# A change to a kernel

A Trainium2 kernel in Tile for eight cores. Each change is traced through the code before it is run; then its result is given, and at the end why.

## The inputs

From the reference program:

~~~python
D_MODEL = 1024
BATCH = 1
SEQ = 256
DEPTH = 2
CHUNK = 64
WINDOW = 128
WINDOW_CHUNKS = WINDOW // CHUNK
EPS = 1e-6
NEG_INF = -1e30
N_Q_HEADS = 8
N_KV_HEADS = 2
HEAD_DIM = 64
ATTN_WIDTH = N_Q_HEADS * HEAD_DIM
KV_WIDTH = N_KV_HEADS * HEAD_DIM
GLA_HEADS = 4
GLA_WIDTH = D_MODEL - ATTN_WIDTH
GLA_HEAD_V = GLA_WIDTH // GLA_HEADS
GLA_KEY_WIDTH = GLA_WIDTH // 2
GLA_HEAD_K = GLA_KEY_WIDTH // GLA_HEADS
GATE_RANK = 16
GATE_TAU = 16.0
D_FF = 2816
IN_COLS = ATTN_WIDTH + 2 * KV_WIDTH + 2 * GLA_KEY_WIDTH + GLA_WIDTH + GATE_RANK + GLA_WIDTH
kernel_name = "hymba_swa_sink_gla_macaron"
_drawn_inputs = setup_float32
def setup_float32(seed: int = 0) -> dict:
    key = jax.random.key(0)
    ks = jax.random.split(key, 24)
    nrm = lambda k, shape, scale: jax.random.normal(k, shape, jnp.float32) * scale
    gain = lambda k, shape: 1.0 + 0.02 * jax.random.normal(k, shape, jnp.float32)
    L, D, F = DEPTH, D_MODEL, D_FF
    return {
        "x": jax.random.normal(ks[0], (BATCH, SEQ, D), jnp.float32),
        "ffn1_norm": gain(ks[1], (L, D)),
        "ffn1_w_gate": nrm(ks[2], (L, D, F), D ** -0.5),
        "ffn1_w_up": nrm(ks[3], (L, D, F), D ** -0.5),
        "ffn1_w_down": nrm(ks[4], (L, F, D), F ** -0.5),
        "mix_norm": gain(ks[5], (L, D)),
        "w_in": nrm(ks[6], (L, D, IN_COLS), D ** -0.5),
        "attn_sinks": nrm(ks[7], (L, N_Q_HEADS), 0.5),
        "attn_out_norm": gain(ks[8], (L, ATTN_WIDTH)),
        "gla_gate_up": nrm(ks[9], (L, GATE_RANK, GLA_KEY_WIDTH), GATE_RANK ** -0.5),
        "gla_gate_bias": nrm(ks[10], (L, GLA_KEY_WIDTH), 0.1),
        "gla_out_norm": gain(ks[11], (L, GLA_HEAD_V)),
        "w_out": nrm(ks[12], (L, D, D), D ** -0.5),
        "ffn2_norm": gain(ks[13], (L, D)),
        "ffn2_w_gate": nrm(ks[14], (L, D, F), D ** -0.5),
        "ffn2_w_up": nrm(ks[15], (L, D, F), D ** -0.5),
        "ffn2_w_down": nrm(ks[16], (L, F, D), F ** -0.5),
        "final_norm": gain(ks[17], (D,)),
    }
def setup_float32(seed=0):
    import zlib
    import numpy as np
    out = dict(_drawn_inputs(seed))
    spreads = {}
    factors = {'ffn1_norm': 3.634,
     'attn_out_norm': 13.384,
     'gla_gate_bias': 2.728,
     'gla_out_norm': 20.429,
     'ffn2_norm': 6.114,
     'final_norm': 8.248,
     'attn_sinks': 4.845}
    for name, (base, spread) in spreads.items():
        noise = np.random.default_rng([zlib.crc32(name.encode()), seed]).standard_normal(out[name].shape)
        drawn = base * np.exp(spread * noise) if base else spread * noise
        out[name] = __import__('jax').numpy.asarray(drawn.astype(out[name].dtype))
    for name, factor in factors.items():
        out[name] = (out[name] * factor).astype(out[name].dtype)
    return out
def setup_inputs():
    return {k: jnp.asarray(v).astype(jnp.bfloat16) for k, v in setup_float32(0).items()}
~~~

## The kernel

This version passes the check below. Lines that stand in the diff are not repeated here, as marked.

~~~python
import ml_dtypes
import numpy as np
import concourse.bass as bass
from concourse import mybir
A = mybir.AluOpType
F = mybir.ActivationFunctionType
BF = mybir.dt.bfloat16
F32 = mybir.dt.float32
AX = mybir.AxisListType.X
ALL = ("core_a", "core_b", "hbm")
EPS = 1e-6
L, D, S, FF, T = 2, 1024, 256, 2816, 128
FC = FF // 8
WIN = 3
GROUPS = [list(range(8))]
LN1P_C = (0.99962038, -0.48664306, 0.25462221, -0.07473615)
def input_shard_spec():
    return {
        "ffn1_w_gate": (None, None, ALL),
        "ffn1_w_up": (None, None, ALL),
        "ffn1_w_down": (None, ALL, None),
        "ffn2_w_gate": (None, None, ALL),
        "ffn2_w_up": (None, None, ALL),
        "ffn2_w_down": (None, ALL, None),
        "mix_norm": (None, ALL),
        "ffn2_norm": (None, ALL),
        "final_norm": (ALL,),
        "attn_sinks": (None, ALL),
        "attn_out_norm": (None, ALL),
        "gla_gate_up": (None, None, ("core_a", "core_b")),
        "gla_gate_bias": (None, ("core_a", "core_b")),
        "gla_out_norm": (None, ("hbm",)),
    }
def _bias_table():
    q = np.arange(256)[:, None]
    k = np.arange(256)[None, :]
    valid = (k // 64 == q // 64) | (k // 64 == q // 64 - 1)
    out = np.zeros((8, 128, 384), np.float32)
    for h in range(8):
        b = np.where(valid, -(2.0 ** -(h + 1)) * np.abs(q - k) * 8.0, -8e30)
        out[h, :, 0:128] = b[0:128, 0:128]
        out[h, :, 128:384] = b[128:256, :]
    return out.astype(ml_dtypes.bfloat16)
def kernel(tc, ins, outs):
    nc = tc.nc
    x_in = ins["x"].rearrange("b s d -> (b s) d")
    out = outs[0].rearrange("b s d -> (b s) d")
    idx = np.arange(128)
    same = (idx[:, None] // 64) == (idx[None, :] // 64)
    tri = ((idx[:, None] <= idx[None, :]) & same)
    c_ident = nc.inline_tensor(np.eye(128, dtype=ml_dtypes.bfloat16), name="c_ident")
    f_np = np.zeros((128, 258), np.float32)
    f_np[:, 0:128] = np.eye(128)
    f_np[:, 128:256] = tri
    f_np[:, 256] = idx < 64
    f_np[:, 257] = idx >= 64
    c_f = nc.inline_tensor(f_np, name="c_f")
    c_mask = nc.inline_tensor(tri.astype(np.uint16), name="c_mask")
    c_bias = nc.inline_tensor(_bias_table(), name="c_bias")
    sel_np = np.zeros((8, 16, 2), np.float32)
    for c in range(8):
        for r in range(8):
            sel_np[c, 2 * r, 0] = 1.0 / 512
            if r // 2 == c // 2:
                sel_np[c, 2 * r + 1, 1] = 1.0 / 128
    c_sel = nc.inline_tensor(sel_np, name="c_sel")
    from contextlib import ExitStack
# ... lines 68 to 85 stand in the diff
            for f in (1, 2):
                wg[l, f] = const.tile([128, 8, FC], BF, name=f"wg{l}{f}")
                wu[l, f] = const.tile([128, 8, FC], BF, name=f"wu{l}{f}")
                wd[l, f] = const.tile([128, 3, D], BF, name=f"wd{l}{f}")
        win = [const.tile([128, 8, 512], BF, name=f"win{l}") for l in range(L)]
        wlr = [const.tile([128, 8, 16], BF, name=f"wlr{l}") for l in range(L)]
        gup = [const.tile([16, 64], BF, name=f"gup{l}") for l in range(L)]
        wo = [const.tile([128, D], BF, name=f"wo{l}") for l in range(L)]
        window = []
        def load(dst, src, gate=True):
            d = nc.sync.dma_start(out=dst, in_=src)
            if gate:
                if len(window) >= WIN:
                    tc.add_manual_dep(d.ins, window[-WIN].ins.name,
                                      mybir.DependencyInfo(mybir.DependencyClass.Sync, mybir.DependencyReason.DATA),
                                      reason="few weight loads in flight")
                window.append(d)
        def load_ffn(l, f):
            for w, n in ((wg, "gate"), (wu, "up")):
                src = ins[f"ffn{f}_w_{n}"][l].rearrange("(k p) c -> p k c", p=128)
                for k in range(0, 8, 2):
                    load(w[l, f][:, k:k + 2, :], src[:, k:k + 2, :])
            d = ins[f"ffn{f}_w_down"][l]
            for c in range(0, D, 512):
                for t in range(3):
                    r = 128 if t < 2 else 96
                    load(wd[l, f][0:r, t, c:c + 512], d[128 * t:128 * t + r, c:c + 512])
        def load_mix(l):
            w = ins["w_in"][l].rearrange("(k p) c -> p k c", p=128)
            load(wlr[l][:], w[:, :, 1792:1808])
            load(gup[l][:], ins["gla_gate_up"][l])
            cols = [pid * 64, 512 + (pid // 4) * 64, 768 + (pid // 2) * 64, 1024 + (pid // 2) * 64,
# ... lines 118 to 135 stand in the diff
        mask = const.tile([128, 128], mybir.dt.uint16, name="mask")
        nc.sync.dma_start(out=mask[:], in_=c_mask[:])
        sel = const.tile([16, 2], F32, name="sel")
        nc.sync.dma_start(out=sel[:], in_=c_sel.rearrange("h p c -> p h c")[:, bass.ds(pid, 1), :].rearrange("p h c -> p (h c)"))
        rowg = const.tile([128, L, 4, 64], BF, name="rowg")
        snk = const.tile([128, L], BF, name="snk")
        for l in range(L):
            nc.sync.dma_start(out=rowg[:, l, 0, :], in_=ins["attn_out_norm"][l:l + 1, :].partition_broadcast(128))
            nc.sync.dma_start(out=rowg[:, l, 1, :], in_=ins["gla_out_norm"][l:l + 1, :].partition_broadcast(128))
            nc.sync.dma_start(out=rowg[:, l, 2, :], in_=ins["gla_gate_bias"][l:l + 1, :].partition_broadcast(128))
        nc.sync.dma_start(out=snk[:], in_=ins["attn_sinks"].rearrange("l o -> o l").partition_broadcast(128))
        load_ffn(0, 2)
# ... lines 148 to 155 stand in the diff
        onesb = const.tile([128, 1], BF, name="onesb")
        nc.vector.memset(onesb[:], 1.0)
        ones8 = const.tile([8, 1], F32, name="ones8")
        nc.vector.memset(ones8[:], 1.0)
        mhalf = const.tile([128, 2], F32, name="mhalf")
        nc.gpsimd.memset(mhalf[:], -0.5)
        att_sb = [const.tile([128, 128], BF, name=f"att_sb{h}") for h in range(2)]
# ... lines 163 to 168 stand in the diff
        stb = [[const.tile([64, 64], BF, name=f"stb_{l}{c}") for c in range(3)] for l in range(L)]
        NS = 6
        xg = [[const.tile([128, 8, T], BF, name=f"xg{s}{h}") for h in range(2)] for s in range(NS + 1)]
        rc = [[const.tile([128, 8, T], BF, name=f"rc{s}{h}") for h in range(2)] for s in range(NS)]
        row8 = [[const.tile([8, T], F32, name=f"row8_{s}{h}") for h in range(2)] for s in range(NS + 1)]
        row16 = [[const.tile([16, T], F32, name=f"row16_{l}{h}") for h in range(2)] for l in range(L)]
        shared = [t[:] for grp in (xg[1:], rc, row8[1:], row16) for pair in grp for t in pair]
        nsem = len(shared)
        cc = es.enter_context(tc.collective(replica_groups=GROUPS, shared_outs=shared, sems=nsem))
        sem_i = [0]
        def exch(dst, src, **pat):
            s = cc.sems[sem_i[0]]
            sem_i[0] += 1
            inc = cc.remote_dma_broadcast_einops(dst, src, remote_sem=s, **pat)
            cc.wait_inc(s, inc, acquire=[dst])
        def fold_gate(l):
            pt = ptr.tile([16, D], BF, name="tr")
            for k in range(8):
# ... lines 187 to 234 stand in the diff
            m = work.tile([128, 1], F32, name=f"m4{h}")
            nc.vector.tensor_scalar(m[:], pt[:, 0:1], mul / D, mul * EPS, op0=A.mult, op1=A.add)
            return m
        def send_partials(s, h, pd):
            snd = work.tile([128, 8, T], BF, name=f"snd{h}")
            nc.scalar.copy(snd[:, 0:4, :], pd[0][:])
# ... lines 241 to 346 stand in the diff
            eb = work.tile([128, 2, 64], F32, name=f"eb{h}")
            nc.scalar.activation(eb[:, 0, :], pb[:, 0:64], F.Exp, scale=1.0 / 16)
# ... lines 349 to 400 stand in the diff
            nc.vector.tensor_scalar(mm[:], pm[:, 0:2], EPS, None, op0=A.add)
            r2 = work.tile([128, 2], F32, name=f"r2{h}")
            nc.gpsimd.tensor_tensor(r2[:], mm[:], mhalf[:], op=A.pow)
            mix = work.tile([128, 128], BF, name=f"mix{h}")
            nc.vector.scalar_tensor_tensor(mix[:, 0:64], oa[:], r2[:, 0:1], rowg[:, l, 0, :], op0=A.mult, op1=A.mult)
            nc.vector.tensor_scalar(mix[:, 64:128], og[:], r2[:, 1:2], None, op0=A.mult)
            px = ptr.tile([128, 128], BF, name="tr")
            nc.tensor.transpose(px[:], mix[:], ident[:])
            mT = work.tile([128, 128], BF, name=f"mT{h}")
            nc.vector.tensor_copy(mT[:], px[:])
            pd = [pdn.tile([128, 4, 128], F32, name="dn") for _ in range(2)]
            for m in range(8):
# ... lines 413 to 427 stand in the diff
            nc.gpsimd.tensor_tensor(rstd[:], m1[:], mhalf[:, 0:1], op=A.pow)
            ob = work.tile([128, D], BF, name=f"ob{h}")
            for q in range(2):
                v = xg[NS][h][:, 4 * q:4 * q + 4, :].rearrange("p r f -> p (r f)")
                if q == 0:
                    nc.vector.tensor_scalar(ob[:, 0:512], v, rstd[:], None, op0=A.mult)
                else:
                    nc.scalar.mul(ob[:, 512:1024], v, rstd[:])
            nc.sync.dma_start(out=out[T * h:T * h + T, :], in_=ob[:])
def ffn_scales(nc, work, m4, mhalf, h):
    hr = work.tile([128, 1], F32, name=f"hr{h}")
    nc.gpsimd.tensor_tensor(hr[:], m4[:], mhalf[:, 0:1], op=A.pow)
    s2 = work.tile([128, 1], F32, name=f"s2{h}")
    nc.vector.reciprocal(s2[:], m4[:])
    return hr, s2
~~~

## The check

Each version is built for the chip and then run in the instruction-level simulator with its race detector on. The run must end, and the outputs must be finite and agree with the reference within bounds. A version can fail by a data race, a semaphore race, a deadlock, NaN or inf, wrong values, a read of memory that it has not written, or a refusal by the build. The simulator fills memory that was never written with NaN and refuses most reads of bytes that still belong to an earlier tile. Tile gives a tile its slot at its first write; tiles of one tag take their slots in the order in which the code first writes them, while other ready work may be reordered; a deadlock over slots is found when the kernel is built.

## Change 1, to the kernel above

~~~diff
--- before.py
+++ after.py
@@ -68,18 +68,24 @@
     with ExitStack() as es:
         const = es.enter_context(tc.sbuf_pool(name="const", bufs=1))
         work = es.enter_context(tc.sbuf_pool(name="work", bufs=1))
-        pgu = es.enter_context(tc.psum_pool(name="pgu", bufs=3))
+        pgt = es.enter_context(tc.psum_pool(name="pgt", bufs=1))
+        pup = es.enter_context(tc.psum_pool(name="pup", bufs=2))
         pdn = es.enter_context(tc.psum_pool(name="pdn", bufs=2))
-        ptr = es.enter_context(tc.psum_pool(name="ptr", bufs=2))
-        psm = es.enter_context(tc.psum_pool(name="psm", bufs=1))
+        ptr = es.enter_context(tc.psum_pool(name="ptr", bufs=1))
+        psm = es.enter_context(tc.psum_pool(name="psm", bufs=2))
+        es.enter_context(tc.manual_schedule(engines={mybir.EngineType.PE}))
         pid = nc.sync.partition_id()
         ident = const.tile([128, 128], BF, name="ident")
         cf = const.tile([128, 258], F32, name="cf")
         xt = [const.tile([128, D], BF, name=f"xt{h}") for h in range(2)]
         nc.sync.dma_start(out=xt[0][:], in_=x_in[0:128, :])
         nc.scalar.dma_start(out=ident[:], in_=c_ident[:])
-        g1f = const.tile([128, 8], BF, name="g1f")
-        nc.scalar.dma_start(out=g1f[:], in_=ins["ffn1_norm"][0, :].rearrange("(k p) -> p k", p=128))
+        grow = const.tile([14, 128], BF, name="grow")
+        nc.scalar.dma_start(out=grow[0:8, :], in_=ins["ffn1_norm"][0, :].rearrange("(k p) -> k p", p=128))
+        nc.scalar.dma_start(out=grow[8:10, :], in_=ins["mix_norm"][:, :])
+        nc.scalar.dma_start(out=grow[10:12, :], in_=ins["ffn2_norm"][:, :])
+        nc.sync.dma_start(out=grow[12:13, :], in_=ins["ffn1_norm"][1:2, bass.ds(pid * 128, 128)])
+        nc.scalar.dma_start(out=grow[13:14, :], in_=ins["final_norm"].rearrange("(o p) -> o p", o=1))
         nc.sync.dma_start(out=xt[1][:], in_=x_in[128:256, :])
         wg, wu, wd = {}, {}, {}
         for l in range(L):
@@ -118,18 +124,13 @@
                     640 + (pid // 4) * 64, 1280 + pid * 64, 1808 + pid * 64]
             for i, c in enumerate(cols):
                 for k in range(0, 8, 4):
-                    load(win[l][:, k:k + 4, 64 * i:64 * i + 64], w[:, k:k + 4, bass.ds(c, 64)])
+                    load(win[l][:, k:k + 4, 64 + 64 * i:128 + 64 * i], w[:, k:k + 4, bass.ds(c, 64)])
             load(wo[l][0:64, :], ins["w_out"][l][bass.ds(pid * 64, 64), :])
             load(wo[l][64:128, :], ins["w_out"][l][bass.ds(pid * 64 + 512, 64), :])
         load_ffn(0, 1)
         xo = const.tile([128, 2, 128], BF, name="xo")
         nc.sync.dma_start(out=xo[:], in_=x_in.rearrange("(h t) d -> t h d", h=2)[:, :, bass.ds(pid * 128, 128)])
         nc.sync.dma_start(out=cf[:], in_=c_f[:])
-        gbf = const.tile([128, 6], BF, name="gbf")
-        nc.sync.dma_start(out=gbf[:, 0:2], in_=ins["mix_norm"].rearrange("l p -> p l"))
-        nc.sync.dma_start(out=gbf[:, 2:4], in_=ins["ffn2_norm"].rearrange("l p -> p l"))
-        nc.sync.dma_start(out=gbf[:, 4:5], in_=ins["ffn1_norm"].rearrange("l p -> p l")[bass.ds(pid * 128, 128), 1:2])
-        nc.sync.dma_start(out=gbf[:, 5:6], in_=ins["final_norm"].rearrange("(p o) -> p o", o=1))
         load_mix(0)
         bias = const.tile([128, 384], BF, name="bias")
         nc.sync.dma_start(out=bias[:], in_=c_bias.rearrange("h p c -> p h c")[:, bass.ds(pid, 1), :].rearrange("p h c -> p (h c)"))
@@ -148,8 +149,6 @@
         load_ffn(1, 1)
         load_mix(1)
         load_ffn(1, 2)
-        gf = const.tile([128, 6], F32, name="gf")
-        nc.vector.tensor_copy(gf[:], gbf[:])
         snf = const.tile([128, 2 * L], F32, name="snf")
         nc.vector.tensor_copy(snf[:, 0:L], snk[:])
         nc.vector.tensor_scalar(snf[:, L:2 * L], snk[:], -1.0, None, op0=A.mult)
@@ -163,6 +162,7 @@
         for t in att_sb:
             nc.gpsimd.memset(t[:], 0.0)
         xres = [const.tile([128, T], F32, name=f"xres{h}") for h in range(2)]
+        xrg = [const.tile([128, T], F32, name=f"xrg{h}") for h in range(2)]
         kT = [const.tile([64, S], BF, name=f"kT{l}") for l in range(L)]
         vtok = [[const.tile([128, 128], BF, name=f"v{l}{h}") for h in range(2)] for l in range(L)]
         st32 = [[const.tile([64, 64], F32, name=f"st32_{l}{c}") for c in range(3)] for l in range(L)]
@@ -187,48 +187,65 @@
                 nc.tensor.transpose(pt[:, 128 * k:128 * k + 128], wlr[l][:, k, :], ident[:])
             lt = work.tile([16, D], BF, name="lrT")
             nc.vector.tensor_copy(lt[:], pt[:])
-            pz = pgu.tile([128, 8, 64], F32, name="gu")
+            pz = pdn.tile([128, 8, 64], F32, name="dn")
             for k in range(8):
                 nc.tensor.matmul(pz[:, k, :], lt[:, 128 * k:128 * k + 128], gup[l][:], start=True, stop=True)
-            nc.vector.tensor_copy(win[l][:, :, 448:512], pz[:])
+            nc.scalar.copy(win[l][:, :, 0:64], pz[:])
         rs = {}
-        for h in range(2):
+        pt = ptr.tile([128, 14], BF, name="tr")
+        nc.tensor.transpose(pt[:], grow[:], ident[0:14, 0:14])
+        gf = const.tile([128, 14], F32, name="gf")
+        nc.vector.tensor_copy(gf[:], pt[:])
+        GCOL = {0: 8, 1: 10, 2: 12, 3: 9, 4: 11, 5: 13}
+        def begin(h):
             sqj = work.tile([128, D], BF, name="sqj")
             ms = work.tile([128, 1], F32, name="ms")
+            for q in range(2):
+                pt = pup.tile([128, 4, 128], BF, name="up")
+                for k in range(4):
+                    nc.tensor.transpose(pt[:, k, :], xt[h][:, 128 * (4 * q + k):128 * (4 * q + k) + 128], ident[:])
+                if q == 0:
+                    nc.vector.tensor_tensor(xg[0][h][:, 4 * q:4 * q + 4, :], pt[:],
+                                            gf[:, 4 * q:4 * q + 4].unsqueeze(2).to_broadcast([128, 4, 128]), op=A.mult)
+                else:
+                    for k in range(4):
+                        nc.scalar.mul(xg[0][h][:, 4 + k, :], pt[:, k, :], gf[:, 4 + k:5 + k])
             nc.scalar.activation(sqj[:], xt[h][:], F.Square, accum_out=ms[:])
             m4 = work.tile([128, 1], F32, name=f"m4{h}")
             nc.vector.tensor_scalar(m4[:], ms[:], 4.0 / D, 4.0 * EPS, op0=A.mult, op1=A.add)
             rs[0, h] = ffn_scales(nc, work, m4, mhalf, h)
-            for q in range(2):
-                pt = ptr.tile([128, 4, 128], BF, name="tr")
-                for k in range(4):
-                    nc.tensor.transpose(pt[:, k, :], xt[h][:, 128 * (4 * q + k):128 * (4 * q + k) + 128], ident[:])
-                nc.vector.tensor_tensor(xg[0][h][:, 4 * q:4 * q + 4, :], pt[:],
-                                        g1f[:, 4 * q:4 * q + 4].unsqueeze(2).to_broadcast([128, 4, 128]), op=A.mult)
-        for h in range(2):
-            po = ptr.tile([128, 128], BF, name="tr")
-            nc.tensor.transpose(po[:], xo[:, h, :], ident[:])
-            nc.vector.tensor_copy(xres[h][:], po[:])
-        def reduce_and_send(s, h):
-            red = work.tile([128, T], F32, name=f"red{h}")
-            nc.vector.tensor_reduce(red[:], rc[s][h][:].rearrange("p r t -> p t r"), axis=AX, op=A.add)
-            nc.vector.tensor_tensor(xres[h][:], xres[h][:], red[:], op=A.add)
-            gcol = {0: 0, 1: 2, 2: 4, 3: 1, 4: 3, 5: 5}[s]
+        def own_residual():
+            for h in range(2):
+                po = ptr.tile([128, 128], BF, name="tr")
+                nc.tensor.transpose(po[:], xo[:, h, :], ident[:])
+                nc.vector.tensor_copy(xres[h][:], po[:])
+                nc.vector.tensor_scalar(xrg[h][:], xres[h][:], gf[:, GCOL[0]:GCOL[0] + 1], None, op0=A.mult)
+        def tail(s, h):
+            ps = psm.tile([128, T], F32, name="sm")
+            for r in range(8):
+                nc.tensor.matmul(ps[:], ident[:], rc[s][h][:, r, :], start=r == 0, stop=r == 7)
+            g = GCOL[s]
             mine = work.tile([128, T], BF, name=f"mine{h}")
-            nc.vector.tensor_scalar(mine[:], xres[h][:], gf[:, gcol:gcol + 1], None, op0=A.mult)
+            nc.vector.scalar_tensor_tensor(mine[:], ps[:], gf[:, g:g + 1], xrg[h][:], op0=A.mult, op1=A.add)
             if s == NS - 1:
                 po = ptr.tile([128, 128], BF, name="tr")
                 nc.tensor.transpose(po[:], mine[:], ident[:])
                 mine = work.tile([128, T], BF, name=f"mineT{h}")
                 nc.vector.tensor_copy(mine[:], po[:])
             exch(xg[s + 1][h][:], mine[:], repeat="R p f -> S p R f")
+            nc.vector.tensor_tensor(xres[h][:], xres[h][:], ps[:], op=A.add)
             sq = work.tile([128, T], BF, name=f"sq{h}")
             nc.scalar.activation(sq[:], xres[h][:], F.Square)
+            if s < NS - 1:
+                n = GCOL[s + 1]
+                nc.vector.tensor_scalar(xrg[h][:], xres[h][:], gf[:, n:n + 1], None, op0=A.mult)
+            yield
             pr = psm.tile([128, 128], F32, name="sm")
             nc.tensor.matmul(pr[0:1, :], onesb[:], sq[:], start=True, stop=True)
             row = work.tile([1, T], F32, name=f"row{h}")
             nc.scalar.copy(row[:], pr[0:1, :])
             exch(row8[s + 1][h][:], row[:], repeat="R o f -> S (R o) f")
+            yield
         def mean_sq(s, h, mul):
             pt = psm.tile([128, 128], F32, name="sm")
             nc.tensor.matmul(pt[:, 0:1], row8[s][h][:], ones8[:], start=True, stop=True)
@@ -241,106 +258,100 @@
             nc.vector.tensor_copy(snd[:, 4:8, :], pd[1][:])
             exch(rc[s][h][:], snd[:], rearrange="R p S f -> S p R f")
         def ffn(s, h, l, f):
+            pg = pgt.tile([128, FC], F32, name="gt")
+            for k in range(8):
+                nc.tensor.matmul(pg[:], xg[s][h][:, k, :], wg[l, f][:, k, :], start=k == 0, stop=k == 7)
             if s > 0:
                 m4 = mean_sq(s, h, 4.0)
                 rs[s, h] = ffn_scales(nc, work, m4, mhalf, h)
             hr, s2 = rs[s, h]
-            pg = pgu.tile([128, FC], F32, name="gu")
-            for k in range(8):
-                nc.tensor.matmul(pg[:], xg[s][h][:, k, :], wg[l, f][:, k, :], start=k == 0, stop=k == 7)
-            pu = pgu.tile([128, FC], F32, name="gu")
-            for k in range(8):
-                nc.tensor.matmul(pu[:], xg[s][h][:, k, :], wu[l, f][:, k, :], start=k == 0, stop=k == 7)
             th = work.tile([128, FC], F32, name=f"th{h}")
             nc.scalar.activation(th[:], pg[:], F.Tanh, scale=hr[:])
             h1 = work.tile([128, FC], F32, name=f"h1{h}")
             nc.vector.scalar_tensor_tensor(h1[:], th[:], 1.0, pg[:], op0=A.add, op1=A.mult)
+            yield
             hb = work.tile([128, FC], BF, name=f"hb{h}")
-            nc.vector.scalar_tensor_tensor(hb[:], pu[:], s2[:], h1[:], op0=A.mult, op1=A.mult)
-            ph = ptr.tile([128, 3, 128], BF, name="tr")
             hT = work.tile([128, 3, 128], BF, name=f"hT{h}")
-            for t in range(3):
-                w = 128 if t < 2 else 96
-                nc.tensor.transpose(ph[0:w, t, :], hb[:, 128 * t:128 * t + w], ident[:])
-            nc.vector.tensor_copy(hT[:, 0:2, :], ph[:, 0:2, :])
-            nc.scalar.copy(hT[0:96, 2, :], ph[0:96, 2, :])
+            W = (128, 128, 96)
+            def up(t):
+                c = slice(128 * t, 128 * t + W[t])
+                pu = pup.tile([128, 128], F32, name="up")
+                for k in range(8):
+                    nc.tensor.matmul(pu[:, 0:W[t]], xg[s][h][:, k, :], wu[l, f][:, k, c], start=k == 0, stop=k == 7)
+                nc.vector.scalar_tensor_tensor(hb[:, c], pu[:, 0:W[t]], s2[:], h1[:, c], op0=A.mult, op1=A.mult)
+            def tp(t):
+                ph = ptr.tile([128, 128], BF, name="tr")
+                nc.tensor.transpose(ph[0:W[t], :], hb[:, 128 * t:128 * t + W[t]], ident[:])
+                (nc.scalar.copy if t == 1 else nc.vector.tensor_copy)(hT[0:W[t], t, :], ph[0:W[t], :])
             pd = [pdn.tile([128, 4, 128], F32, name="dn") for _ in range(2)]
-            for m in range(8):
-                for t in range(3):
-                    w = 128 if t < 2 else 96
-                    nc.tensor.matmul(pd[m // 4][:, m % 4, :], wd[l, f][0:w, t, 128 * m:128 * m + 128],
-                                     hT[0:w, t, :], start=t == 0, stop=t == 2)
+            def down(t):
+                for m in range(8):
+                    nc.tensor.matmul(pd[m // 4][:, m % 4, :], wd[l, f][0:W[t], t, 128 * m:128 * m + 128],
+                                     hT[0:W[t], t, :], start=t == 0 and m % 4 == 0, stop=t == 2 and m % 4 == 3)
+            up(0)
+            yield
+            up(1)
+            tp(0)
+            up(2)
+            tp(1)
+            down(0)
+            tp(2)
+            yield
+            down(1)
+            down(2)
             send_partials(s, h, pd)
             yield
-            reduce_and_send(s, h)
-            yield
         def mixer(s, h, l):
+            pp = pgt.tile([128, 320], F32, name="gt")
+            for k in range(8):
+                nc.tensor.matmul(pp[:], xg[s][h][:, k, :], win[l][:, k, 0:320], start=k == 0, stop=k == 7)
             m1 = mean_sq(s, h, 1.0)
+            pv = pup.tile([128, 192], F32, name="up")
+            for k in range(8):
+                nc.tensor.matmul(pv[:], xg[s][h][:, k, :], win[l][:, k, 320:512], start=k == 0, stop=k == 7)
             rstd = work.tile([128, 1], F32, name=f"rstd{h}")
             nc.gpsimd.tensor_tensor(rstd[:], m1[:], mhalf[:, 0:1], op=A.pow)
+            zt = work.tile([128, 64], F32, name=f"zt{h}")
+            nc.vector.scalar_tensor_tensor(zt[:], pp[:, 0:64], rstd[:], rowg[:, l, 2, :], op0=A.mult, op1=A.add)
+            qk = work.tile([128, 128], BF, name=f"qk{h}")
+            nc.scalar.mul(qk[:], pp[:, 64:192], rstd[:])
+            az = work.tile([128, 64], F32, name=f"az{h}")
+            nc.vector.scalar_tensor_tensor(az[:], zt[:], -1.0, zt[:], op0=A.mult, op1=A.max)
+            ex = work.tile([128, 64], F32, name=f"ex{h}")
+            nc.scalar.activation(ex[:], az[:], F.Exp, scale=-1.0)
             hr = work.tile([128, 1], F32, name=f"hr{h}")
             nc.vector.tensor_scalar(hr[:], rstd[:], 0.5, None, op0=A.mult)
             r8 = work.tile([128, 1], F32, name=f"r8{h}")
             nc.vector.tensor_scalar(r8[:], rstd[:], 0.125, None, op0=A.mult)
-            pp = pgu.tile([128, 512], F32, name="gu")
-            for k in range(8):
-                nc.tensor.matmul(pp[:], xg[s][h][:, k, :], win[l][:, k, :], start=k == 0, stop=k == 7)
-            qk = work.tile([128, 128], BF, name=f"qk{h}")
-            nc.vector.tensor_scalar(qk[:], pp[:, 0:128], rstd[:], None, op0=A.mult)
-            zt = work.tile([128, 64], F32, name=f"zt{h}")
-            nc.vector.scalar_tensor_tensor(zt[:], pp[:, 448:512], rstd[:], rowg[:, l, 2, :], op0=A.mult, op1=A.add)
-            nc.scalar.mul(vtok[l][h][:], pp[:, 256:384], rstd[:])
-            az = work.tile([128, 64], F32, name=f"az{h}")
-            nc.vector.scalar_tensor_tensor(az[:], zt[:], -1.0, zt[:], op0=A.mult, op1=A.max)
-            ex = work.tile([128, 64], F32, name=f"ex{h}")
-            nc.scalar.activation(ex[:], az[:], F.Exp, scale=-1.0)
-            w0 = work.tile([128, 64], F32, name=f"w0{h}")
-            nc.vector.tensor_scalar(w0[:], ex[:], LN1P_C[3], LN1P_C[2], op0=A.mult, op1=A.add)
-            for c in (1, 0):
-                nc.vector.tensor_tensor(w0[:], w0[:], ex[:], op=A.mult)
-                nc.vector.tensor_scalar(w0[:], w0[:], LN1P_C[c], None, op0=A.add)
-            nc.vector.tensor_tensor(w0[:], w0[:], ex[:], op=A.mult)
-            ew = work.tile([128, 64], F32, name=f"ew{h}")
-            nc.scalar.activation(ew[:], w0[:], F.Exp, scale=-1.0)
-            nc.vector.scalar_tensor_tensor(ew[:], ex[:], 1.0, ew[:], op0=A.add, op1=A.mult)
-            nc.vector.scalar_tensor_tensor(w0[:], w0[:], -1.0, ew[:], op0=A.add, op1=A.add)
-            la = work.tile([128, 64], F32, name=f"la{h}")
-            nc.vector.scalar_tensor_tensor(la[:], zt[:], 0.0, w0[:], op0=A.min, op1=A.subtract)
+            nc.scalar.mul(vtok[l][h][:], pv[:, 0:128], rstd[:])
             pt = ptr.tile([64, 2, 128], BF, name="tr")
             nc.tensor.transpose(pt[:, 0, :], qk[:, 0:64], ident[:])
             nc.tensor.transpose(pt[:, 1, :], qk[:, 64:128], ident[:])
             qT = work.tile([64, 128], BF, name=f"qT{h}")
-            nc.vector.tensor_copy(qT[:], pt[:, 0, :])
-            nc.scalar.copy(kT[l][:, T * h:T * h + T], pt[:, 1, :])
+            nc.scalar.copy(qT[:], pt[:, 0, :])
+            nc.vector.tensor_copy(kT[l][:, T * h:T * h + T], pt[:, 1, :])
+            w0 = work.tile([128, 64], F32, name=f"w0{h}")
+            nc.vector.tensor_scalar(w0[:], ex[:], LN1P_C[3], LN1P_C[2], op0=A.mult, op1=A.add)
+            nc.vector.tensor_tensor(w0[:], w0[:], ex[:], op=A.mult)
+            nc.vector.scalar_tensor_tensor(w0[:], w0[:], LN1P_C[1], ex[:], op0=A.add, op1=A.mult)
+            nc.vector.scalar_tensor_tensor(w0[:], w0[:], LN1P_C[0], ex[:], op0=A.add, op1=A.mult)
+            ew = work.tile([128, 64], F32, name=f"ew{h}")
+            nc.scalar.activation(ew[:], w0[:], F.Exp, scale=-1.0)
+            la = work.tile([128, 64], F32, name=f"la{h}")
+            nc.vector.scalar_tensor_tensor(la[:], zt[:], 0.0, w0[:], op0=A.min, op1=A.subtract)
             nk = T * (h + 1)
-            sc = pgu.tile([128, 256], F32, name="gu")
+            sc = pup.tile([128, 256], F32, name="up")
             nc.tensor.matmul(sc[:, 0:nk], qT[:], kT[l][:, 0:nk], start=True, stop=False)
             nc.tensor.matmul(sc[:, 0:nk], ident[:], bias[:, T * h:T * h + nk], start=False, stop=True)
             mx = work.tile([128, 1], F32, name=f"mx{h}")
             nc.vector.reduce_max(mx[:], sc[:, 0:nk], axis=AX)
             nm = work.tile([128, 1], F32, name=f"nm{h}")
             nc.vector.tensor_scalar(nm[:], mx[:], -0.125, snf[:, L + l:L + l + 1], op0=A.mult, op1=A.min)
+            nc.vector.scalar_tensor_tensor(ew[:], ex[:], 1.0, ew[:], op0=A.add, op1=A.mult)
+            nc.vector.scalar_tensor_tensor(la[:], la[:], 1.0, ew[:], op0=A.add, op1=A.subtract)
             pr = work.tile([128, 256], BF, name=f"pr{h}")
             den = work.tile([128, 1], F32, name=f"den{h}")
             nc.scalar.activation(pr[:, 0:nk], sc[:, 0:nk], F.Exp, bias=nm[:], scale=0.125, accum_out=den[:])
-            esk = work.tile([128, 1], F32, name=f"esk{h}")
-            nc.scalar.activation(esk[:], snf[:, l:l + 1], F.Exp, bias=nm[:])
-            rden = work.tile([128, 1], F32, name=f"rden{h}")
-            nc.vector.tensor_tensor(rden[:], den[:], esk[:], op=A.add)
-            nc.vector.reciprocal(rden[:], rden[:])
-            pq = ptr.tile([128, 2, 128], BF, name="tr")
-            for i in range(h + 1):
-                nc.tensor.transpose(pq[:, i, :], pr[:, 128 * i:128 * i + 128], ident[:])
-            pT = work.tile([128, 2, 128], BF, name=f"pT{h}")
-            nc.vector.tensor_copy(pT[:, 0:h + 1, :], pq[:, 0:h + 1, :])
-            po = pgu.tile([128, 2, 64], F32, name="gu")
-            for i in range(h + 1):
-                nc.tensor.matmul(po[:, 0, :], pT[:, i, :], vtok[l][i][:, 0:64], start=i == 0, stop=i == h)
-            oa = work.tile([128, 64], F32, name=f"oa{h}")
-            ssq = work.tile([128, 2], F32, name=f"ssq{h}")
-            jk = work.tile([128, 64], BF, name=f"jk{h}")
-            nc.vector.tensor_scalar(oa[:], po[:, 0, :], rden[:], None, op0=A.mult)
-            nc.scalar.activation(jk[:], oa[:], F.Square, accum_out=ssq[:, 0:1])
             pb = psm.tile([128, 128], F32, name="sm")
             nc.tensor.matmul(pb[:, 0:64], cf[:, 128:256], la[:], start=True, stop=True)
             nc.tensor.matmul(pb[0:64, 64:66], la[:], cf[:, 256:258], start=True, stop=True)
@@ -349,52 +360,75 @@
             nc.scalar.activation(eb[:, 1, :], pb[:, 0:64], F.Exp, scale=-1.0 / 16)
             dec = work.tile([64, 2], F32, name=f"dec{h}")
             nc.scalar.activation(dec[:], pb[0:64, 64:66], F.Exp, scale=1.0 / 16)
+            esk = work.tile([128, 1], F32, name=f"esk{h}")
+            nc.scalar.activation(esk[:], snf[:, l:l + 1], F.Exp, bias=nm[:])
+            pq = ptr.tile([128, 2, 128], BF, name="tr")
+            for i in range(h + 1):
+                nc.tensor.transpose(pq[:, i, :], pr[:, 128 * i:128 * i + 128], ident[:])
+            pT = work.tile([128, 2, 128], BF, name=f"pT{h}")
+            nc.vector.tensor_copy(pT[:, 0:h + 1, :], pq[:, 0:h + 1, :])
+            yield
             qke = work.tile([128, 2, 64], BF, name=f"qke{h}")
-            nc.vector.scalar_tensor_tensor(qke[:, 0, :], pp[:, 128:192], r8[:], eb[:, 0, :], op0=A.mult, op1=A.mult)
-            nc.vector.scalar_tensor_tensor(qke[:, 1, :], pp[:, 192:256], rstd[:], eb[:, 1, :], op0=A.mult, op1=A.mult)
+            nc.vector.scalar_tensor_tensor(qke[:, 0, :], pp[:, 192:256], r8[:], eb[:, 0, :], op0=A.mult, op1=A.mult)
+            nc.vector.scalar_tensor_tensor(qke[:, 1, :], pp[:, 256:320], rstd[:], eb[:, 1, :], op0=A.mult, op1=A.mult)
+            po = pdn.tile([128, 64], F32, name="dn")
+            for i in range(h + 1):
+                nc.tensor.matmul(po[:], pT[:, i, :], vtok[l][i][:, 0:64], start=i == 0, stop=i == h)
             pe = ptr.tile([64, 2, 128], BF, name="tr")
             nc.tensor.transpose(pe[:, 0, :], qke[:, 0, :], ident[:])
             nc.tensor.transpose(pe[:, 1, :], qke[:, 1, :], ident[:])
             qkT = work.tile([64, 2, 128], BF, name=f"qkT{h}")
-            nc.vector.tensor_copy(qkT[:], pe[:])
-            pa = pgu.tile([128, 128], F32, name="gu")
-            nc.tensor.matmul(pa[:], qkT[:, 1, :], qkT[:, 0, :], start=True, stop=True)
-            nc.vector.copy_predicated(att_sb[h][:], mask[:], pa[:])
-            pstt = pgu.tile([64, 2, 64], F32, name="gu")
+            nc.scalar.copy(qkT[:], pe[:])
+            pstt = psm.tile([64, 2, 64], F32, name="sm")
             vg = vtok[l][h][:, 64:128]
-            states = []
+            rden = work.tile([128, 1], F32, name=f"rden{h}")
+            nc.vector.tensor_tensor(rden[:], den[:], esk[:], op=A.add)
+            nc.vector.reciprocal(rden[:], rden[:])
             for c in range(2):
                 ch = 2 * h + c
                 if ch == 3:
                     break
                 nc.tensor.matmul(pstt[:, c, :], qke[64 * c:64 * c + 64, 1, :], vg[64 * c:64 * c + 64, :], start=True, stop=True)
+            pa = pup.tile([128, 128], F32, name="up")
+            nc.tensor.matmul(pa[:], qkT[:, 1, :], qkT[:, 0, :], start=True, stop=True)
+            nc.vector.copy_predicated(att_sb[h][:], mask[:], pa[:])
+            for c in range(2):
+                ch = 2 * h + c
+                if ch == 3:
+                    break
                 if ch == 0:
                     nc.vector.tensor_scalar(st32[l][0][:], pstt[:, c, :], dec[:, c:c + 1], None, op0=A.mult)
                 else:
                     nc.vector.tensor_tensor(st32[l][ch][:], st32[l][ch - 1][:], pstt[:, c, :], op=A.add)
                     nc.vector.tensor_scalar(st32[l][ch][:], st32[l][ch][:], dec[:, c:c + 1], None, op0=A.mult)
-                nc.vector.tensor_copy(stb[l][ch][:], st32[l][ch][:])
-            pog = pgu.tile([128, 64], F32, name="gu")
+                nc.gpsimd.tensor_copy(stb[l][ch][:], st32[l][ch][:])
+            oa = work.tile([128, 64], F32, name=f"oa{h}")
+            ssq = work.tile([128, 2], F32, name=f"ssq{h}")
+            jk = work.tile([128, 64], BF, name=f"jk{h}")
+            nc.vector.tensor_scalar(oa[:], po[:], rden[:], None, op0=A.mult)
+            nc.scalar.activation(jk[:], oa[:], F.Square, accum_out=ssq[:, 0:1])
+            pog = pdn.tile([128, 64], F32, name="dn")
             for c in range(2):
                 rows = slice(64 * c, 64 * c + 64)
                 first = 2 * h + c == 0
                 nc.tensor.matmul(pog[rows, :], att_sb[h][:, rows], vg, start=True, stop=first)
                 if not first:
                     nc.tensor.matmul(pog[rows, :], qkT[:, 0, rows], stb[l][2 * h + c - 1][:], start=False, stop=True)
-            nc.scalar.activation(jk[:], pog[:], F.Square, accum_out=ssq[:, 1:2])
+            jk2 = work.tile([128, 64], BF, name=f"jk2{h}")
+            nc.scalar.activation(jk2[:], pog[:], F.Square, accum_out=ssq[:, 1:2])
             p2 = psm.tile([128, 128], F32, name="sm")
             nc.tensor.transpose(p2[0:2, :], ssq[:], cf[:, 0:128])
             row2 = work.tile([2, T], F32, name=f"row2{h}")
             nc.vector.tensor_copy(row2[:], p2[0:2, :])
             exch(row16[l][h][:], row2[:], repeat="R o f -> S (R o) f")
-            yield
             thr = work.tile([128, 64], F32, name=f"thr{h}")
-            nc.scalar.activation(thr[:], pp[:, 384:448], F.Tanh, scale=hr[:])
+            nc.scalar.activation(thr[:], pv[:, 128:192], F.Tanh, scale=hr[:])
             gr = work.tile([128, 64], F32, name=f"gr{h}")
-            nc.vector.scalar_tensor_tensor(gr[:], thr[:], 1.0, pp[:, 384:448], op0=A.add, op1=A.mult)
+            nc.vector.scalar_tensor_tensor(gr[:], thr[:], 1.0, pv[:, 128:192], op0=A.add, op1=A.mult)
             nc.vector.scalar_tensor_tensor(gr[:], gr[:], hr[:], rowg[:, l, 1, :], op0=A.mult, op1=A.mult)
             og = work.tile([128, 64], F32, name=f"og{h}")
             nc.vector.tensor_tensor(og[:], pog[:], gr[:], op=A.mult)
+            yield
             pm = psm.tile([128, 128], F32, name="sm")
             nc.tensor.matmul(pm[:, 0:2], row16[l][h][:], sel[:], start=True, stop=True)
             mm = work.tile([128, 2], F32, name=f"mm{h}")
@@ -413,15 +447,44 @@
                 nc.tensor.matmul(pd[m // 4][:, m % 4, :], wo[l][:, 128 * m:128 * m + 128], mT[:], start=True, stop=True)
             send_partials(s, h, pd)
             yield
-            reduce_and_send(s, h)
-            yield
         stages = [("ffn", 0, 1), ("mix", 0, 0), ("ffn", 0, 2), ("ffn", 1, 1), ("mix", 1, 0), ("ffn", 1, 2)]
+        gens = {}
         for s, (kind, l, f) in enumerate(stages):
-            gen = [ffn(s, h, l, f) if kind == "ffn" else mixer(s, h, l) for h in range(2)]
-            for h in ((0, 0, 1, 1) if kind == "ffn" else (0, 0, 1, 0, 1, 1)):
-                next(gen[h])
-            if kind == "ffn" and f == 1:
-                fold_gate(l)
+            for h in range(2):
+                gens["m", s, h] = ffn(s, h, l, f) if kind == "ffn" else mixer(s, h, l)
+                gens["t", s, h] = tail(s, h)
+        def step(what, s, h):
+            if s >= 0:
+                next(gens[what, s, h])
+        begin(0)
+        begin(1)
+        for s, (kind, l, f) in enumerate(stages):
+            if kind == "ffn":
+                for h in range(2):
+                    o = (s, 0) if h else (s - 1, 1)
+                    step("m", s, h)
+                    if s == 0 and h == 0:
+                        own_residual()
+                    step("m", s, h)
+                    step("t", *o)
+                    step("m", s, h)
+                    step("t", *o)
+                    step("m", s, h)
+                    if f == 1 and h == 0:
+                        fold_gate(l)
+            else:
+                step("t", s - 1, 1)
+                step("t", s - 1, 1)
+                step("m", s, 0)
+                step("m", s, 0)
+                step("m", s, 1)
+                step("m", s, 0)
+                step("m", s, 1)
+                step("t", s, 0)
+                step("t", s, 0)
+                step("m", s, 1)
+        step("t", NS - 1, 1)
+        step("t", NS - 1, 1)
         for h in range(2):
             m1 = mean_sq(NS, h, 1.0)
             rstd = work.tile([128, 1], F32, name=f"rstd{h}")
~~~

### Trace

1. Hunks in order.
 - Pools: `pgu`(3), `ptr`(2), `psm`(1) become `pgt`(1), `pup`(2), `ptr`(1), `psm`(2); `pdn` stays at 2. PE goes under `manual_schedule`.
 - `g1f`/`gbf` become the rows of `grow` [14,128], transposed into `gf` [128,14].
 - `win` columns move up by 64, with the folded gate at 0:64.
 - `xrg` is added. `fold_gate` takes its `pz` from tag "dn" and copies on ScalarE.
 - `begin`, `own_residual` and `tail` replace the prologue and `reduce_and_send`; the reduction moves to PE with `ident`.
 - `ffn` splits the up projection into three tiles, and `down(t)` changes its start flags.
 - `mixer` splits `pp` into `pp`/`pv`, reorders work, and issues both `pstt` matmuls before the reads of `pstt`.
 - A new driver steps the generators.

2. Banks: 1+2+2+1+2 = 8 of 2 KiB each. The largest tiles are `pz` at 8*64*4 = 2048 B, `pd` at 4*128*4 = 2048 B and the `fold_gate` transpose at 1024*2 = 2048 B. Each fits one bank, so PSUM is exactly full.

3. Gains. `mix_norm` is sharded to [2,128] and fills rows 8:10; `ffn2_norm` fills 10:12; row 12 is `ffn1_norm[1]` at `pid * 128`; row 13 is `final_norm`; rows 0:8 are layer 0's `ffn1_norm`. All 14 rows have a writer before `nc.tensor.transpose(pt[:], grow[:], ident[0:14, 0:14])`. The bf16 output has an even run of 14. `GCOL = {0: 8, 1: 10, 2: 12, 3: 9, 4: 11, 5: 13}` is the old map plus 8 throughout. Correct.

4. `win` columns. Pieces i=0..6 land at 64 to 512: q 64:128, k 128:192, GLA q 192:256, GLA k 256:320, v 320:384, GLA v 384:448, gate 448:512. The code reads `pp[:, 0:64]` for z, `64:192` for q and k, `192:256` and `256:320` in `qke`, then `pv[:, 0:128]` and `pv[:, 128:192]`. All agree, and 0:64 is filled by `nc.scalar.copy(win[l][:, :, 0:64], pz[:])` before the mixer.

5. Driver counts. `ffn` has 4 yields and gets 4 steps; `mixer` has 3 and gets 3 per half; `tail` has 2 and gets 2.
 - Stage 0: tail(0,0) runs inside half 1, and tail(0,1) at the start of stage 1.
 - Stage 2, half 0, needs `xg[2][0]` from tail(1,0), stepped in stage 1. tail(1,1) runs within half 0, before half 1 reads `xg[2][1]`.
 - Last: tail(5,0) in half 1, tail(5,1) after the loop.
 Exchanges: 12 partials + 24 in tails + 4 `row16` = 40. `nsem` = 12+12+12+4 = 40. No consumer precedes its producer.

6. Could one-slot tags close a cycle with PE in code order? In the mixer, `pv` and `sc` hold both "up" slots, and `pa` is third. `sc` is last read by the `pr` activation, which needs only `nm`, so a slot frees. `pp` is last read by `qke` in part 2, before half 1's `pp`. `pv` is last read by `gr`, also in part 2, before half 1's `pv`. "dn": `po` and `pog` end at `oa`, `jk2` and `og`, all before part 3's `pd`. "sm" never needs more than two, since `pb` ends at `dec`. In `ffn`, `tp(1)` waits only for the copy of `tp(0)`, and `pz` follows `send_partials`. Code order is feasible at every first write.

7. Does `start=t == 0 and m % 4 == 0` spoil accumulation? Each `pd` tile is one bank. For t=0, m=0 clears the whole bank's written bits and overwrites columns 0:128; m=1..3 find clear bits and overwrite. t=1 and t=2 find set bits and add. The Trainium skill's PSUM page names this idiom: first flag only on the first matmul in the bank, with disjoint columns. m=4 does the same for the second bank. Sound.

8. Arithmetic. Old `la` is min(z,0) − (w0 − 1 + ew); new is (min(z,0) − w0) + 1 − ew, which is equal. The polynomial gives ((c3·ex+c2)·ex+c1)·ex+c0, times ex, as before. `tail`: `mine` = ps·g + xres_old·g with `xrg` built from `GCOL[s]`; then `xres` adds `ps`, and `xrg` is rebuilt with `GCOL[s+1]`. Equal to the old sum. Each of these Vector instructions has one PSUM tensor input.

9. Tags. `jk2` and `jk` differ; `hr`, `s2`, `m4` carry h, and their readers precede the next writer. `nc.gpsimd.tensor_copy(stb…)` is SBUF to SBUF, legal for that engine.

10. `pstt`. Old loop, h=0: matmul c=0, then VectorE reads `pstt[:, 0, :]` into `st32`, then matmul c=1. The bank-level tracker makes the c=1 write wait for that VectorE read, and the read waits for matmul c=0; so the two writes were kept apart. The new first loop holds only `nc.tensor.matmul(pstt[:, c, :], qke[64 * c:64 * c + 64, 1, :], vg[64 * c:64 * c + 64, :], start=True, stop=True)`. For h=0 it runs c=0 with operands on partitions 0:64 and c=1 with operands on 64:128, back to back, as PE order is fixed.

11. Are those writes ordered? K=64 and M=64 each, so row tiles (0,0) and (64,0). Both outputs go to partitions 0:64, quadrants 0 and 1, of one bank: columns 0:64 and 64:128. The Trainium skill's TensorE page states that matmuls in distinct row groups run concurrently, starting about 4 ns apart. Its PSUM page states that different row tiles may not access one bank at the same time, that this raises a collision at 4 or more fp32 columns, and that software must synchronise them. Here there are 64 columns. Automatic dependencies give two TensorE writes queue order only, which is not enough across row tiles. No line stands between the two matmuls, and the removed VectorE read was the wait. For h=1, c=0 runs and c=1 breaks, so only h=0 is exposed, in both layers.

12. Another such pair? `pog` takes `att_sb` with K=128, then `qkT` from partition 0: overlapping row groups. Its c=0 and c=1 outputs go to different quadrants. `sel`, `ones8` and `lt` all start at partition 0. K=96 in `down` starts at 0 too. No other pair mixes row tiles in a bank.

13. Slots, indices, gains, flags and driver order all close. The one open fault is step 11: the removed interleaving leaves two concurrent row-tile writes to the `pstt` bank on every schedule, first in stage 1, half 0. The forecast is a PSUM bank conflict reported as a race; the doubt is whether the detector models row tiles on one engine.

Verdict before the run: it fails with a data race (chance of passing: 36 in 100).

### Result

The version failed with a data race.

~~~text
concourse.bass_interp.WorkerRaceCondition: Worker process crashed during simulation: 1 (exit code 1), 2 (exit code 1), 3 (exit code 1), 4 (exit code 1), 5 (exit code 1), 6 (exit code 1), 7 (exit code 1), 8 (exit code 1)
Worker 1 raised bass_rust.PsumBankConflict: PSUM bank conflict (core 0): PE WRITE(sm_729) and the earlier PE WRITE(sm_729) both use PSUM bank 6, partitions 0-31, and nothing orders them: the earlier instruction is PE instruction #395 and engine PE is only synchronized with PE instructions through #387. PSUM collision: two Tensor Engine matmuls from different row tiles (stationary operands at SBUF partitions 0 and 64, tiling mode 64x64) write the same PSUM bank quadrant (partitions 0-63 and 0-63) without ordering. The PE array runs different row tiles of one tiling mode concurrently; on trn2 th [cut]
Prior Instruction I-733 :  PE Matmult out=[dt.float32@sm_729_set:[[128, 64], [1, 64]]] in=[dt.bfloat16@v00_281_set+64:[[128, 64], [1, 64]], dt.bfloat16@qke0_719_set+64:[[128, 64], [1, 64]]] start_tensor_calc=True stop_tensor_calc=True tile_size=(64, 64) tile_position=(0, 0) ldweights=False  layer=timed_kernel
Current Instruction I-734 :  PE Matmult out=[dt.float32@sm_729_set+64:[[128, 64], [1, 64]]] in=[dt.bfloat16@v00_281_set+8256:[[128, 64], [1, 64]], dt.bfloat16@qke0_719_set+8256:[[128, 64], [1, 64]]] start_tensor_calc=True stop_tensor_calc=True tile_size=(64, 64) tile_position=(64, 0) ldweights=False  update:S[PE_88]+=2 layer=timed_kernel
Prior Instruction Traceback:
File "kernel.py", line 479, in kernel
step("m", s, 0)
File "kernel.py", line 458, in step
next(gens[what, s, h])
File "kernel.py", line 391, in mixer
nc.tensor.matmul(pstt[:, c, :], qke[64 * c:64 * c + 64, 1, :], vg[64 * c:64 * c + 64, :], start=True, stop=True)
Current Instru
~~~

## Trying a fix

Steps 10 and 11 found it: I-733 and I-734 are the c=0 and c=1 writes of `pstt`, `sm_729`, bank 6, tile positions (0, 0) and (64, 0), with nothing between them. Each write needs its own bank; tag "sm" has two slots, and `pb` is finished by then.

~~~diff
--- before.py
+++ after.py
@@ -380,5 +380,5 @@
             qkT = work.tile([64, 2, 128], BF, name=f"qkT{h}")
             nc.scalar.copy(qkT[:], pe[:])
-            pstt = psm.tile([64, 2, 64], F32, name="sm")
+            pstt = [psm.tile([64, 64], F32, name="sm") for _ in range(2 - h)]
             vg = vtok[l][h][:, 64:128]
             rden = work.tile([128, 1], F32, name=f"rden{h}")
@@ -389,5 +389,5 @@
                 if ch == 3:
                     break
-                nc.tensor.matmul(pstt[:, c, :], qke[64 * c:64 * c + 64, 1, :], vg[64 * c:64 * c + 64, :], start=True, stop=True)
+                nc.tensor.matmul(pstt[c][:], qke[64 * c:64 * c + 64, 1, :], vg[64 * c:64 * c + 64, :], start=True, stop=True)
             pa = pup.tile([128, 128], F32, name="up")
             nc.tensor.matmul(pa[:], qkT[:, 1, :], qkT[:, 0, :], start=True, stop=True)
@@ -398,7 +398,7 @@
                     break
                 if ch == 0:
-                    nc.vector.tensor_scalar(st32[l][0][:], pstt[:, c, :], dec[:, c:c + 1], None, op0=A.mult)
+                    nc.vector.tensor_scalar(st32[l][0][:], pstt[c][:], dec[:, c:c + 1], None, op0=A.mult)
                 else:
-                    nc.vector.tensor_tensor(st32[l][ch][:], st32[l][ch - 1][:], pstt[:, c, :], op=A.add)
+                    nc.vector.tensor_tensor(st32[l][ch][:], st32[l][ch - 1][:], pstt[c][:], op=A.add)
                     nc.vector.tensor_scalar(st32[l][ch][:], st32[l][ch][:], dec[:, c:c + 1], None, op0=A.mult)
                 nc.gpsimd.tensor_copy(stb[l][ch][:], st32[l][ch][:])
~~~

Two live tiles never share a bank, so the two row tiles may overlap harmlessly. PSUM stays at 8 banks. Both "sm" slots are now held in part 2 of half 0, but `p2` waits only for the `st32` reads, which need no later matmul, so no cycle closes. The remaining doubt is a second fault in the rewritten schedule that the early stop in stage 1 hid. Chance of passing: 80 in 100.

The patched version passed the check.

The run confirms that separate banks remove the conflict and that tag "sm" has room; the patched version was not run on a chip. It cures the fault: the two matmuls may still overlap, and half 0 merely takes a second "sm" slot for a while. "Each write needs its own bank" is too strong, since the kernel before the change shared one bank safely behind a wait. "`p2` waits only for the `st32` reads" holds for its slot; its transpose also needs `ssq`, whose second column is computed from `pog`.

## Why change 1 failed

The rule that decides is in the Trainium skill's PSUM page: different row tiles of one tiling mode must not write one bank × quadrant unordered, and disjoint columns do not help. Before the change, VectorE's read between the two matmuls protected them, because Tile orders a same-bank pair on two engines. A chip is harmed too: that page measures error 1004 at four or more fp32 columns per matmul, and here there are 64.

The trace in hindsight. The forecast was right, and steps 10 and 11 decided it.

Two side remarks are false. Step 6: "`tp(1)` waits only for the copy of `tp(0)`"; it also needs `hb[:, 128:256]`, written by VectorE in `up(1)`. Step 8: "Each of these Vector instructions has one PSUM tensor input"; `mine` and the `xres` add read `ps`, while the `w0`, `la` and `xrg` instructions read no PSUM.

Recounted and sound: 8 banks, 40 exchanges against 40 semaphores. The result settles step 13's doubt whether the detector models row tiles on one engine. The patched version's pass supports the closings on code it shares, in the simulator.

To carry over. When a loop that alternates a matmul with a read of its PSUM tile is split so that the matmuls run back to back, check whether their operands start at different SBUF partitions, making different row tiles of one tiling mode, while their outputs share a bank and quadrant. Queue order on TensorE does not separate those writes.
